# A change to a kernel

A Trainium2 kernel in Tile. Each change is traced through the code before it is run; then its result is given, and at the end why.

## The inputs

From the reference program:

~~~python
D_MODEL = 1024
BATCH = 1
SEQ = 512
DEPTH = 1
CHUNK = 128
RET_HEADS = 4
RET_DK = 128
RET_DV = 256
RET_QK_W = RET_HEADS * RET_DK
RET_V_W = RET_HEADS * RET_DV
SGU_GROUPS = 4
SGU_W = 1024
SGU_GW = SGU_W // SGU_GROUPS
D_FF = 2816
CONV_W = 3
ROPE_BASE = 10000.0
EPS = 1e-6
IN_SPLITS = (RET_QK_W, RET_QK_W, RET_V_W, RET_V_W, SGU_W, SGU_W, D_MODEL, D_MODEL)
IN_W = sum(IN_SPLITS)
kernel_name = "hybrid_retention_sgu_convffn_block"
_drawn_inputs = setup_inputs
def setup_inputs(seed: int = 0) -> dict:
    key = jax.random.key(seed)
    ks = jax.random.split(key, 20)
    f32 = jnp.float32
    nrm = lambda k, shape, s: jax.random.normal(k, shape, f32) * s
    gamma0 = 1.0 - 2.0 ** (-5.0 - np.arange(RET_HEADS, dtype=np.float32))
    logit0 = jnp.asarray(np.log(gamma0) - np.log1p(-gamma0), f32)
    return {
        "x": nrm(ks[0], (BATCH, SEQ, D_MODEL), 1.0),
        "g_pre_mix": 1.0 + nrm(ks[1], (D_MODEL,), 0.05),
        "w_in": nrm(ks[2], (D_MODEL, IN_W), D_MODEL ** -0.5),
        "ret_decay_logit": logit0[None, :] + nrm(ks[3], (2, RET_HEADS), 0.1),
        "sgu_ln_g": 1.0 + nrm(ks[4], (SGU_W,), 0.05),
        "sgu_ln_b": nrm(ks[5], (SGU_W,), 0.02),
        "w_spatial": nrm(ks[6], (SGU_GROUPS, CHUNK, CHUNK), CHUNK ** -0.5),
        "b_spatial": nrm(ks[7], (SGU_GROUPS, CHUNK), 0.02),
        "w_ret_o": nrm(ks[8], (RET_V_W, D_MODEL), RET_V_W ** -0.5),
        "w_sgu_o": nrm(ks[9], (SGU_W, D_MODEL), SGU_W ** -0.5),
        "w_out": nrm(ks[10], (D_MODEL, D_MODEL), D_MODEL ** -0.5),
        "g_post_mix": 1.0 + nrm(ks[11], (D_MODEL,), 0.05),
        "g_pre_ffn": 1.0 + nrm(ks[12], (D_MODEL,), 0.05),
        "w_up": nrm(ks[13], (D_MODEL, 2 * D_FF), D_MODEL ** -0.5),
        "conv_w": nrm(ks[14], (CONV_W, 2 * D_FF), CONV_W ** -0.5),
        "conv_b": nrm(ks[15], (2 * D_FF,), 0.02),
        "w_down": nrm(ks[16], (D_FF, D_MODEL), D_FF ** -0.5),
        "g_post_ffn": 1.0 + nrm(ks[17], (D_MODEL,), 0.05),
    }
def setup_inputs(seed=0):
    import zlib
    import numpy as np
    out = dict(_drawn_inputs(seed))
    spreads = {}
    factors = {'sgu_ln_b': 4.193, 'b_spatial': 4.633, 'conv_b': 3.396}
    for name, (base, spread) in spreads.items():
        noise = np.random.default_rng([zlib.crc32(name.encode()), seed]).standard_normal(out[name].shape)
        drawn = base * np.exp(spread * noise) if base else spread * noise
        out[name] = __import__('jax').numpy.asarray(drawn.astype(out[name].dtype))
    for name, factor in factors.items():
        out[name] = (out[name] * factor).astype(out[name].dtype)
    return out
~~~

## The kernel

This version passes the check below. Parts that the changes do not touch are left out, as marked.

~~~python
from contextlib import ExitStack
import numpy as np
import concourse.bass as bass
import concourse.tile as tile
from concourse import mybir
from concourse.masks import make_identity
from concourse._compat import with_exitstack
F32 = mybir.dt.float32
F32R = mybir.dt.float32r
AF = mybir.ActivationFunctionType
ALU = mybir.AluOpType
P = 128
D = 1024
S = 512
NT = S // P
KD = D // P
DFF = 2816
NF = DFF // P
H = 4
DK = 128
DV = 256
EPS = 1e-6
NW = 146
U0, GATE0, GATE1 = 32, 40, 72
LOOK = 4
NBLK = 66
WARM = 12
RES_OUT = 6
DOWN0 = NW - NF
DP = 9
WHOLE = NF - 2 * DP
EAGER = 7
UP0 = DOWN0 - 2 * NF
EARLY = 4
COUPLES = [(i, i + 1) for i in range(4, 20, 2)]
PRE, FFNG, LNG, LNB = 0, 8, 16, 24
CW, CB = 32, 32 + 3 * 2 * NF
DEC = CB + 2 * NF
NPAR = DEC + 8
@with_exitstack
def tile_block(ctx: ExitStack, tc, xT, x, wall, par, cs, wsp, bsp, gpost, gffn, out):
    nc = tc.nc
    sb = ctx.enter_context(tc.tile_pool(name="sb", bufs=1))
    pp = ctx.enter_context(tc.tile_pool(name="pp", bufs=8, space=bass.MemoryType.PSUM))
    dp_ = ctx.enter_context(tc.tile_pool(name="dp", bufs=1, space=bass.MemoryType.DRAM))
    uid = [0]
    def nm(s):
        uid[0] += 1
        return f"{s}_{uid[0]}"
    def blk(dt=F32, n="blk", shape=(P, S)):
        return sb.tile(list(shape), dt, tag="blk", bufs=NBLK, name=nm(n))
    pads = {"hi192": 16, "lo64": 32}
    def pad(n):
        if n in pads:
            const("pad_" + n, [P, pads.pop(n)])
    def hi192(n, dt=F32R):
        pad("hi192")
        return sb.tile([P, S], dt, tag="hi192", bufs=5, name=nm(n))
    def lo64(n, dt=F32R):
        pad("lo64")
        return sb.tile([P, S], dt, tag="lo64", bufs=5, name=nm(n))
    def tmp(n="tmp", shape=(P, S)):
        return sb.tile(list(shape), F32, tag="tmp", bufs=6, name=nm(n))
    def halves(n):
        return [blk(n=n), blk(n=n)]
    def small(n, w, bufs=2):
        return sb.tile([P, w], F32, tag=n, bufs=bufs, name=nm(n))
    def ps(shape=(P, S)):
        return pp.tile(list(shape), F32, tag="ps", name=nm("ps"))
    def const(n, shape):
        return sb.tile(list(shape), F32, tag=n, bufs=1, name=n)
    def copy(o, i):
        return nc.scalar.activation(out=o, in_=i, func=AF.Copy)
    def as32(t):
        return t.bitcast(F32)
    def split(hi, lo, src):
        copy(hi, src)
        nc.vector.tensor_sub(lo, src, as32(hi))
    RES1 = NW - 22 - 44
    RES0 = RES1 - RES_OUT
    FORMS = ("B11", "B21", "T1", "T2", "T3", "T4", "B22")
    units = []
    i = 0
    while i < NW:
        pair = [(f, i) for f in FORMS]
        if U0 <= i < GATE0:
            units += pair
            i += 2
        elif GATE0 <= i < GATE1:
            units += pair[:4] + [("blk", i + 2)] + pair[4:] + [("blk", i + 3)]
            i += 4
        elif i == UP0 + 2 * COUPLES[0][0]:
            for a, b in COUPLES:
                pair = [(f, UP0 + 2 * a) for f in FORMS]
                units += pair[:4] + [("blk", UP0 + 2 * b)] + pair[4:] + [("blk", UP0 + 2 * b + 1)]
            i = UP0 + 2 * COUPLES[-1][1] + 2
        elif i == DOWN0:
            for _ in range(2):
                pairs = [[("q", i + j), ("t", i + j)] for j in range(DP)]
                whole = [[("blk", i + DP)], [("blk", i + DP + 1)]]
                for u in pairs[:4] + whole[:1] + pairs[4:6] + whole[1:] + pairs[6:] if i == DOWN0 else pairs + whole:
                    units += u
                i += DP + WHOLE // 2
        else:
            units.append(("blk", i))
            i += 1
    w_ready, w_pos, w_held, w_raw = {}, [0, 0], [0], {}
    def raw_tile():
        return sb.tile([P, 1024], F32, tag="raw", bufs=4, name=nm("raw"))
    AT_64, AT_192 = 16, 48
    def slot(n, at=0, w=1024):
        return sb.tile([P, 1088], F32R, tag="w4", bufs=9, name=nm(n))[:, at : at + w]
    def w_block(i):
        raw = raw01[i] if i < 2 else raw_tile()
        resident = RES0 <= i < RES1
        if i > 1:
            nc.sync.dma_start(raw, wall[i])
        if resident:
            hi, lo = [], []
            for c in range(2):
                h_, l_ = blk(F32R, "wh"), blk(F32R, "wl")
                split(h_, l_, raw[:, c * S : (c + 1) * S])
                hi.append(h_)
                lo.append(l_)
        else:
            at = AT_192 if i >= DOWN0 else AT_64 if UP0 <= i < UP0 + EARLY else 0
            hi, lo = slot("wh", at), slot("wl", at)
            if i < 2:
                first_blocks(i, hi, lo, raw)
            else:
                with behind():
                    split(hi, lo, raw)
        return hi, lo
    def w_form(form, i):
        if form == "B11":
            a, b = raw_tile(), raw_tile()
            nc.sync.dma_start(a, wall[i])
            nc.sync.dma_start(b, wall[i + 1])
            w_raw["B11"], w_raw["B12"] = a[:, :S], a[:, S:]
            w_raw["B22"], w_raw["B21"] = b[:, :S], b[:, S:]
        elif form == "T1":
            t = raw_tile()
            w_raw["T1"], w_raw["T2"], w_raw["T3"], w_raw["T4"] = t[:, :S], t[:, S:], w_raw["B12"], t[:, S:]
            nc.vector.tensor_add(w_raw["T1"], w_raw["B11"], w_raw["B12"])
            nc.vector.tensor_add(w_raw["T3"], w_raw["B12"], w_raw["B22"])
            nc.gpsimd.tensor_tensor(out=w_raw["T2"], in0=w_raw["T1"], in1=w_raw["B22"], op=ALU.add)
        elif form == "T4":
            nc.gpsimd.tensor_tensor(out=w_raw["T4"], in0=w_raw["T2"], in1=w_raw["B21"], op=ALU.add)
        w = slot("wf", 0, 1088)
        lo, hi = w[:, AT_64 : AT_64 + S], w[:, S + AT_192 : 2 * S + AT_192]
        split(hi, lo, w_raw[form])
        return hi, lo
    def w_down(form, i):
        if form == "q":
            raw = w_raw["q"] = raw_tile()
            nc.sync.dma_start(raw, wall[i])
            raw = raw[:, : 3 * 256]
        else:
            b, raw = w_raw["q"], raw_tile()
            two = "p (n c) -> p n c"
            nc.vector.tensor_tensor(
                out=raw[:, :512].rearrange(two, n=2), in0=b[:, :512].rearrange(two, n=2),
                in1=b[:, None, 768:].to_broadcast([P, 2, 256]), op=ALU.add,
            )
            nc.vector.tensor_add(raw[:, 512:768], raw[:, :256], b[:, 256:512])
            nc.vector.tensor_add(raw[:, 768:], raw[:, 512:768], b[:, 512:768])
        w = 768 if form == "q" else 1024
        at = 0 if form == "q" and (i - DOWN0) % (DP + WHOLE // 2) < 2 else AT_192
        hi, lo = slot("dh", at, w), slot("dl", at, w)
        split(hi, lo, raw)
        return hi, lo
    def w_unit(u):
        return w_block(u[1]) if u[0] == "blk" else (w_down if u[0] in "qt" else w_form)(*u)
    def w_size(u):
        return 2 if u[0] in ("blk", "q", "t") else 1
    def w_get(look=LOOK):
        i = w_pos[0]
        w_pos[0] += 1
        room = 2 * look + (2 if w_size(units[i]) == 2 else 0)
        n = sum(w_size(u) for u in units[i : w_pos[1]])
        while w_pos[1] < len(units) and (w_pos[1] <= i or n + w_size(units[w_pos[1]]) <= max(room, 9 if look == LOOK else 0)):
            u = units[w_pos[1]]
            w_ready[w_pos[1]] = w_unit(u)
            w_pos[1] += 1
            n += w_size(u)
        return w_ready.pop(i)
    def mm3(o, ah, al, bh, bl, start, stop, skip=False):
        nc.tensor.matmul(o, ah, bh, start=start, stop=False, skip_group_check=skip)
        nc.tensor.matmul(o, ah, bl, start=False, stop=False, skip_group_check=skip)
        nc.tensor.matmul(o, al, bh, start=False, stop=stop, skip_group_check=skip)
    part = const("part", [P, NPAR])
    raw01 = [raw_tile() for _ in range(2)]
    x01 = [tmp("xT") for _ in range(2)]
    T0, T1 = slice(0, 256), slice(256, 512)
    PIECES = slice(0, P), slice(P, S), slice(S, 2 * S)
    HALVES = slice(0, S), slice(S, 2 * S)
# ... lines 197 to 207 left out
    warm = blk(n="warm", shape=(P, P))
    nc.vector.memset(warm, 0.0)
    w16 = warm.bitcast(mybir.dt.bfloat16)
    copy(wact, warm[:, 0:16])
    def col(i):
        return part[:, i : i + 1]
    xh, xl, xg = [], [], {}
    def x_high(k, t, f):
        return nc.scalar.activation(out=xh[k][:, f], in_=t[:, f], func=AF.Copy, scale=col(PRE + k))
    def load_x(k):
        xh.append(blk(F32R, "xh"))
        xl.append(blk(F32R, "xl"))
        if k < 2:
            return x01[k]
        t = tmp("xT")
        nc.sync.dma_start(t, xT[k])
        with behind():
            x_high(k, t, slice(0, S))
        return t
    def x_low(k, t, f=slice(0, S)):
        return nc.vector.scalar_tensor_tensor(
            out=xl[k][:, f], in0=t[:, f], scalar=col(PRE + k), in1=as32(xh[k][:, f]), op0=ALU.mult, op1=ALU.subtract
        )
    lasts = []
    def behind():
        both = ExitStack()
        for ins in lasts:
            both.enter_context(tc.issue_after(ins))
        return both
    def first_blocks(i, hi, lo, raw):
        last = {}
        def w_high(f, eng=copy):
            return eng(hi[:, f], raw[:, f])
        def w_low(f):
            return nc.vector.tensor_sub(lo[:, f], raw[:, f], as32(hi[:, f]))
        a, b, c = PIECES
        steps = (
            (x_high, 0, x01[0], T0), (w_high, a, nc.vector.tensor_copy), (w_high, b), (w_low, a), (w_low, b),
            (x_low, 0, x01[0], T0), (x_high, 0, x01[0], T1), (x_low, 0, x01[0], T1), (w_high, c), (w_low, c),
        ) if i == 0 else (
            (x_high, 1, x01[1], slice(0, S)), (x_low, 1, x01[1]),
            (w_high, HALVES[0]), (w_low, HALVES[0]), (w_high, HALVES[1]), (w_low, HALVES[1]),
        )
        for f, *args in steps:
            last[f] = tc.keep_in_program_order(f(*args))
        lasts[:] = last[w_high].ins, last[w_low].ins
    def x_scaled(k, t):
        xg[k] = blk(n="xg")
        nc.scalar.activation(out=xg[k], in_=t, func=AF.Copy, scale=col(PRE + k))
# ... lines 257 to 272 left out
        wh, wl = w_get(1 if k < 4 else LOOK)
# ... lines 274 to 289 left out
    def x_forms(k, a=None, b=None, forms=forms):
        a, b = a or xg[k], b or xg[k + 4]
        s_ = blk(n="xs")
        nc.vector.tensor_sub(s_[:, T0], a[:, T1], b[:, T1])
        nc.vector.tensor_sub(s_[:, T1], s_[:, T0], a[:, T0])
        nc.vector.tensor_sub(a[:, T0], a[:, T0], a[:, T1])
        nc.vector.tensor_add(a[:, T1], b[:, T0], s_[:, T1])
        for names, s_ in (("S1", "S2"), s_), (("S3", "S4"), a):
            h_, l_ = blk(F32R, "sh"), blk(F32R, "sl")
            split(h_, l_, s_)
            for n, t in zip(names, (T0, T1)):
                forms[n].append((h_[:, t], l_[:, t]))
# ... lines 302 to 306 left out
    def rsqrt(o, v, scale, w):
        t = small("rs", 16, 4)
        nc.gpsimd.tensor_scalar(
            out=t[:, :w], in0=v, scalar1=scale, scalar2=EPS, op0=ALU.mult, op1=ALU.add
        )
        nc.gpsimd.tensor_tensor(out=o, in0=t[:, :w], in1=nhalf[:, :w], op=ALU.pow)
# ... lines 313 to 348 left out
    raw = []
    for m in range(8):
        t = blk(n="qkraw")
        if m % 2:
            nc.vector.tensor_copy(t, qk[m])
        else:
            copy(t, qk[m])
        raw.append(t)
    rb = ps()
    for t in range(NT):
        nc.tensor.matmul(
            rb[:, t * P : (t + 1) * P],
            rstd[:, t : t + 1].to_broadcast([P, P]),
            ident,
            start=True,
            stop=True,
        )
    rbc = blk(n="rbc")
# ... lines 367 to 373 left out
    def iota(o, pattern, base, mult):
        nc.gpsimd.iota(
            o, pattern=pattern, base=base, channel_multiplier=mult,
            allow_small_or_imprecise_dtypes=True,
        )
    (dp, dn), (xp, xn) = halves("dd"), halves("xx")
    def clip(o, i, op):
        v.tensor_scalar(out=o, in0=i, scalar1=0.0, scalar2=None, op0=op)
# ... lines 382 to 397 left out
    def powers(o, p, n, h):
        v.tensor_scalar(out=o, in0=p, scalar1=lg[:, h : h + 1], scalar2=None, op0=ALU.mult)
        v.scalar_tensor_tensor(
            out=o, in0=n, scalar=lg[:, 4 + h : 5 + h], in1=o, op0=ALU.mult, op1=ALU.add
        )
        nc.scalar.activation(out=o, in_=o, func=AF.Exp)
        return o
    def rotary(m):
        a, b = blk(n="rot"), tmp("rb")
        v.tensor_mul(a, raw[m], cosr)
        v.tensor_mul(b[0:64], raw[m][64:128], sinr[64:128])
        v.tensor_mul(b[64:128], raw[m][0:64], sinr[0:64])
        v.tensor_add(a, a, b)
        return a
    def parts(src, n, held=True):
        h_, l_ = (hi192(n), lo64(n)) if held else (blk(F32R, n), blk(F32R, n))
        split(h_, l_, src)
        return h_, l_
    hd = {}
    def prep(h):
        k = rotary(4 + h)
        kp = parts(k, "k")
        q = rotary(h)
        qp = parts(q, "q", False)
        xi = powers(tmp("xi"), xp, xn, h)
        v.tensor_mul(q, q, xi)
        hd[h] = [qp, kp, parts(q, "qx"), k]
    def k_rows(h):
        k = hd[h][3]
        p = ps()
        for t in range(NT):
            nc.tensor.transpose(p[:, t * P : (t + 1) * P], k[:, t * P : (t + 1) * P], ident)
        kt = tmp("kt")
        v.tensor_mul(
            kt.rearrange("p (t d) -> p t d", t=NT),
            p.rearrange("p (t d) -> p t d", t=NT),
            zt[:, h, :, None].to_broadcast([P, NT, P]),
        )
        hd[h][3] = parts(kt, "kz")
    def t_group():
        acc = [ps() for _ in range(NT)]
        for kp in range(4):
            wh, wl = w_get()
            for t in range(NT):
                c = slice(t * P, (t + 1) * P)
                for kk in range(2):
                    k = 2 * kp + kk
                    f = slice(kk * S, (kk + 1) * S)
                    nc.tensor.matmul(acc[t], xh[k][:, c], wh[:, f], start=k == 0, stop=False)
                    nc.tensor.matmul(acc[t], xh[k][:, c], wl[:, f], start=False, stop=False)
                    nc.tensor.matmul(acc[t], xl[k][:, c], wh[:, f], start=False, stop=k == KD - 1)
            yield acc
    vh, vl = {}, {}
    def v_evac(acc, nh):
        for t in range(NT):
            h_, l_ = blk(F32R, "vh"), blk(F32R, "vl")
            nc.scalar.activation(out=h_, in_=acc[t], func=AF.Copy, scale=rstd[:, t : t + 1])
            v.scalar_tensor_tensor(
                out=l_, in0=acc[t], scalar=rstd[:, t : t + 1], in1=as32(h_),
                op0=ALU.mult, op1=ALU.subtract,
            )
            vh[t, nh], vl[t, nh] = h_, l_
    prep(0)
    for acc in t_group():
        pass
    v_evac(acc, 0)
    o_sb = {}
    mv = const("mv", [P, NT, H, 2])
    orstd = const("orstd", [P, H, NT])
    def scores(h):
# ... lines 468 to 470 left out
        for c in range(2):
            s = ps()
            n = slice(c * 256, (c + 1) * 256)
            for i in range(2):
                m = slice((2 * c + i) * P, (2 * c + i + 1) * P)
                mm3(s[:, i * 256 : (i + 1) * 256], kh[:, m], kl[:, m], qh[:, n], ql[:, n], True, True)
            m = tmp("sm")
            v.scalar_tensor_tensor(
# ... lines 479 to 482 left out
    def states(h):
        nh, e = h // 2, slice((h % 2) * DV, (h % 2 + 1) * DV)
        kh, kl = hd[h][3]
        s = ps()
        for d in range(2):
            for i in range(2):
                t = 2 * d + i
                c = slice(t * P, (t + 1) * P)
                mm3(s[:, d * DV : (d + 1) * DV], kh[:, c], kl[:, c], vh[t, nh][:, e], vl[t, nh][:, e],
                    i == 0, i == 1)
        return parts(s, "st", False)
    def values(h, sm, st):
        nh, e = h // 2, slice((h % 2) * DV, (h % 2 + 1) * DV)
        xh_, xl_ = hd[h][2]
        for n2 in range(2):
            o = ps()
            for nn in range(2):
                n = 2 * n2 + nn
                oo = o[:, nn * DV : (nn + 1) * DV]
                for i in range(2):
                    c = slice(i * 256 + nn * P, i * 256 + (nn + 1) * P)
                    t = 2 * n2 + i
                    mm3(oo, sm[n2][0][:, c], sm[n2][1][:, c], vh[t, nh][:, e], vl[t, nh][:, e],
                        i == 0, False)
                c = slice(n * P, (n + 1) * P)
                d = slice((1 - n2) * DV, (2 - n2) * DV)
                mm3(oo, xh_[:, c], xl_[:, c], st[0][:, d], st[1][:, d], False, True)
            for nn in range(2):
                n = 2 * n2 + nn
                oo = o[:, nn * DV : (nn + 1) * DV]
                if (n, nh) not in o_sb:
                    o_sb[n, nh] = blk(n="o")
                bs = small("bs", 6, 4)
# ... lines 516 to 528 left out
    srstd = const("srstd", [P, NT])
    def sv_evac(acc, nh):
        for t in range(NT):
            z = blk(n="sv")
            nc.scalar.activation(
                out=z, in_=acc[t], func=AF.Gelu_apprx_tanh, scale=rstd[:, t : t + 1]
            )
            v.bn_stats(out=sst[:, t, nh, :], in_=z)
            svz[t, nh] = z
        if nh == 1:
            for t in range(NT):
                v.bn_aggr(out=smv[:, t, :], in_=sst[:, t].rearrange("p a b -> p (a b)"))
            rsqrt(srstd, smv[:, :, 1], 1.0, NT)
    def sv_norm():
        for t in range(NT):
            for q in range(2):
                z = svz[t, q]
                v.tensor_scalar(
                    out=z, in0=z, scalar1=smv[:, t, 0:1], scalar2=srstd[:, t : t + 1],
                    op0=ALU.subtract, op1=ALU.mult,
                )
    ogh, ogl = [], []
    def transposed(src, hi, lo):
        for f in range(4):
            p = ps()
            for t in range(NT):
                nc.tensor.transpose(p[:, t * P : (t + 1) * P], src[t][:, f * P : (f + 1) * P], ident)
            h_, l_ = blk(F32R, "gh"), blk(F32R, "gl")
            split(h_, l_, p)
            hi.append(h_)
            lo.append(l_)
    def g_evac(acc, nh):
        for t in range(NT):
            g = tmp("g")
            nc.scalar.activation(out=g, in_=acc[t], func=AF.Silu, scale=rstd[:, t : t + 1])
            v.tensor_mul(o_sb[t, nh], o_sb[t, nh], g)
        if nh == 0:
            transposed([o_sb[t, nh] for t in range(NT)], ogh, ogl)
# ... lines 567 to 581 left out
    for h in range(H):
        gen = t_group()
        k_rows(h)
        sm = scores(h)
        acc = next(gen)
        st = states(h)
        next(gen)
        if h + 1 < H:
            prep(h + 1)
        values(h, sm, st)
        for _ in gen:
            pass
        (v_evac, sv_evac, sv_evac, g_evac)[h](acc, (1, 0, 1, 0)[h])
    ones, one = blk(F32R, "ones", (P, P)), blk(n="one", shape=(P, P))
    nc.gpsimd.memset(one, 1.0)
    copy(ones, one)
    nc.sync.dma_start(wst, wsp)
    wst_parts = blk(F32R, "wsth"), blk(F32R, "wstl")
    split(*wst_parts, wst)
    rws = lo64("rws", F32)
    for n, acc in enumerate(t_group()):
        if n < 2:
            for k in (n + 2, n + 6):
                t = tmp("xT")
                nc.gpsimd.dma_start(t, xT[k])
                x_scaled(k, t)
            x_forms(n + 2)
    sv_norm()
    g_evac(acc, 1)
    turned = last_turn()
    def f_block(ah, al, n, between=None):
        wh, wl = w_get()
        o = ps()
        for k in range(n):
            if between and k == n // 2:
                between()
            c = slice(k * P, (k + 1) * P)
            mm3(o, wh[:, c], wl[:, c], ah[k], al[k], k == 0, k == n - 1)
        return o
    class Pair:
        def __init__(self, func, alloc, a=None, scale=None):
            self.func, self.t, self.scale = func, [alloc(), alloc()], scale
            self.h, self.l, self.forms = a or (xh, xl, forms)
            self.b = [ps() for _ in range(3)]
        def product(self, b, act, first, w=None):
            wh, wl = w or w_get()
            o = self.b[b][:, T0]
            for k in range(4):
                c = slice(k * P, (k + 1) * P)
                h_, l_ = act(k)
                for n, (w_, a_) in enumerate(((wh, h_), (wh, l_), (wl, h_))):
                    nc.tensor.matmul(
                        o, w_[:, c], a_, start=first and k == n == 0, stop=k == 3 and n == 2,
                        skip_group_check=True,
                    )
            return o
        def x(self, first, t):
            return lambda k: (self.h[first + k][:, t], self.l[first + k][:, t])
        def s(self, n):
            return lambda k: self.forms[n][k]
        def part1(self):
            c0, c1 = self.t
            o = self.product(0, self.x(0, T0), True)
            copy(c0[:, T0], o)
            o = self.product(1, self.x(4, T0), True)
            v.tensor_add(c0[:, T0], o, c0[:, T0])
            self.product(2, self.s("S1"), True)
            o = self.product(0, self.s("S2"), False)
            copy(c1[:, T0], o)
            if self.scale is not None:
                v.tensor_mul(c0[:, T0], c0[:, T0], self.scale[:, T0])
        def part2(self):
            c0, c1 = self.t
            o = self.product(0, self.s("S3"), False)
            copy(c1[:, T1], o)
            v.tensor_sub(c1[:, T1], self.b[2][:, T0], c1[:, T1])
            self.w = w_get(), w_get()
        def part3(self):
            c0, c1 = self.t
            o = self.product(0, self.x(4, T1), False, self.w[0])
            if self.scale is None:
                copy(c0[:, T1], o)
            else:
                v.tensor_mul(c0[:, T1], o, self.scale[:, T1])
                nc.scalar.activation(out=c0, in_=c0, func=self.func)
            o = self.product(2, self.s("S4"), False, self.w[1])
            v.tensor_sub(c1[:, T0], o, c1[:, T0])
            if self.scale is not None:
                v.tensor_mul(c1, c1, self.scale)
                nc.scalar.activation(out=c1, in_=c1, func=self.func)
    bst = lo64("bst", F32)
    nc.gpsimd.dma_start(bst, bsp.rearrange("g p -> (g p)")[None, :].to_broadcast([P, S]))
    uT, late = [], None
    U_HOMES = [lambda: lo64("u", F32), lambda: hi192("u", F32)] + [lambda: blk(n="u")] * 2 + [lambda: hi192("u", F32)] * 4
    for j in range(KD // 2):
        p = Pair(AF.Gelu_apprx_tanh, lambda: U_HOMES.pop()(), None, rbc)
        with tc.issue_after(turned) if j == 0 else ExitStack():
            p.part1()
        if late:
            late.part3()
        p.part2()
        late = p
        uT += p.t
    yh, yl = [], []
    def mix(j):
        gs = slice((j // 2) * P, (j // 2 + 1) * P)
        add = tmp("add", (P, P))
        v.scalar_tensor_tensor(
            out=add, in0=rws[:, gs], scalar=col(LNB + j), in1=bst[:, gs],
            op0=ALU.mult, op1=ALU.add,
        )
        o = ps()
        for t in range(NT):
            nc.tensor.matmul(
                o[:, t * P : (t + 1) * P],
                svz[t, j // 4][:, (j % 4) * P : (j % 4 + 1) * P],
                wst[:, gs],
                start=True,
                stop=True,
            )
        m = tmp("mix")
        v.scalar_tensor_tensor(
            out=m.rearrange("p (t q) -> p t q", t=NT),
            in0=o.rearrange("p (t q) -> p t q", t=NT),
            scalar=col(LNG + j),
            in1=add[:, None, :].to_broadcast([P, NT, P]),
            op0=ALU.mult,
            op1=ALU.add,
        )
        v.tensor_mul(uT[j], m, uT[j])
# ... lines 712 to 715 left out
    def gated_pair(ah, al, late=None):
        p = Pair(AF.Sigmoid, lambda: tmp("sig"), None, rbc)
        p.part1()
        if late:
            late.part3()
        o = [f_block(ah, al, KD)]
        p.part2()
        o.append(f_block(ah, al, KD, p.part3))
        return zip(o, p.t)
    r = []
    for j in range(KD // 2):
        for o, t in gated_pair(ogh, ogl, late if j == 0 else None):
            b = (lo64("r", F32) if j == 0 else hi192("r", F32) if j < 3 else blk(n="r"))
            v.tensor_mul(b, o, t)
            r.append(b)
# ... lines 731 to 733 left out
    for j in range(KD // 2):
        for i, (o, t) in enumerate(gated_pair(yh, yl)):
            v.tensor_mul(t, o, t)
            nc.gpsimd.tensor_tensor(out=t, in0=t, in1=r[2 * j + i], op=ALU.add)
            h_, l_ = blk(F32R, "mh"), blk(F32R, "ml")
            split(h_, l_, t)
            mh.append(h_)
            ml.append(l_)
    def bcast(src, n):
        t = halves(n)
        for i in range(2):
            nc.gpsimd.dma_start(t[i], src[None, i * S : (i + 1) * S].to_broadcast([P, S]))
        return t
    class Down:
        def __init__(self, ah, al, nk, res):
            self.a, self.nk, self.res = (ah, al), nk, res
            self.acc = [[ps(), ps()] for _ in range(NT)]
            for k in range(nk - res):
                wh, wl = w_get()
                for t in range(NT):
                    for n in range(2):
                        f = slice(n * S, (n + 1) * S)
                        self.mms(t, k, n, wh[:, f], wl[:, f])
            self.held = [w_get() for _ in range(res)]
        def mms(self, t, k, n, bh, bl):
            c = slice(t * P, (t + 1) * P)
            ah, al = self.a[0][k][:, c], self.a[1][k][:, c]
            o = self.acc[t][n]
            nc.tensor.matmul(o, ah, bh, start=k == 0, stop=False)
            nc.tensor.matmul(o, ah, bl, start=False, stop=False)
            nc.tensor.matmul(o, al, bh, start=False, stop=k == self.nk - 1)
        def finish(self, t, n):
            for i, (wh, wl) in enumerate(self.held):
                self.mms(t, self.nk - self.res + i, n, wh[n], wl[n])
            return self.acc[t][n]
    def mean_square(q, i, p):
        j = tmp("junk")
        nc.scalar.activation(out=j, in_=p, func=AF.Square, scale=D ** -0.5, accum_out=q[:, i : i + 1])
    def row_scale(q):
        s_, o = small("qs", 1, 4), small("qr", 1, 4)
        v.scalar_tensor_tensor(
            out=s_, in0=q[:, 0:1], scalar=EPS, in1=q[:, 1:2], op0=ALU.add, op1=ALU.add
        )
        nc.gpsimd.tensor_tensor(out=o, in0=s_, in1=nhalf[:, 0:1], op=ALU.pow)
        return o
# ... lines 779 to 781 left out
    x1 = [[dp_.tile([P, S], F32, tag=f"x1_{t}{n}", name=f"x1_{t}{n}") for n in range(2)] for t in range(NT)]
    for k in range(KD):
        h2h.append(blk(F32R, "h2h"))
        h2l.append(blk(F32R, "h2l"))
    def norms(t, acc):
        xt = halves("x1")
        for n in range(2):
# ... lines 789 to 831 left out
    def h2_rows(t, pf):
        for k in range(KD):
            if t == 0 and k % 2 == 0:
                h2.append(halves("h2"))
            at = (k % 2) * 256 + (t % 2) * P
            nc.scalar.activation(
                out=h2[k // 2][t // 2][:, at : at + P], in_=pf[k], func=AF.Copy, scale=col(FFNG + k)
            )
    early_w, early_o = [], []
    def early(e, q):
        if q == 0:
            early_w.append(w_get(1))
            early_o.append(ps())
        wh, wl = early_w[e]
        f = slice(q * 256, (q + 1) * 256)
        for k in range(KD):
            c = slice(k * P, (k + 1) * P)
            mm3(early_o[e][:, f], wh[:, c], wl[:, c], h2h[k][:, f], h2l[k][:, f], k == 0, k == KD - 1)
    dn_ = Down(mh, ml, KD, RES_OUT)
    zs = {}
    for t in range(NT):
        acc = [dn_.finish(t, 0)]
        if t > 1:
            turn(t - 2, zs[t - 2])
        acc.append(dn_.finish(t, 1))
        zs[t] = norms(t, acc)
    early(0, 0)
    rows2, _ = turn(2, zs[2])
# ... lines 860 to 867 left out
    def conv(o, m):
# ... lines 869 to 872 left out
        v.scalar_tensor_tensor(
            out=c[:, 1:S], in0=o[:, 0 : S - 1], scalar=col(CW + 3 * m), in1=c[:, 1:S],
            op0=ALU.mult, op1=ALU.add,
        )
        v.scalar_tensor_tensor(
            out=c[:, 0 : S - 1], in0=o[:, 1:S], scalar=col(CW + 3 * m + 2), in1=c[:, 0 : S - 1],
            op0=ALU.mult, op1=ALU.add,
        )
        return c
    def gated(ca, cb):
        nc.scalar.activation(out=ca, in_=ca, func=AF.Gelu_apprx_tanh)
        gp.append(blk(n="gp"))
        v.tensor_mul(gp[-1], ca, cb)
    def two_parts(t):
        h_, l_ = blk(F32R, "fh"), blk(F32R, "fl")
        split(h_, l_, t)
        return h_, l_
    firsts = []
    def down_forms(j):
        a, b = gp[2 * j], gp[2 * j + 1]
        if j > 1:
            first = blk(F32R, "fa")
            first = first[:, T0], first[:, T1]
        else:
            if j == 0:
                firsts.extend((hi192("fa"), lo64("fa")))
            first = [t[:, (T0, T1)[j]] for t in firsts]
        split(*first, a[:, T0])
        s_ = blk(n="fs")
        v.tensor_sub(s_[:, T0], a[:, T1], b[:, T1])
        v.tensor_sub(s_[:, T1], s_[:, T0], a[:, T0])
        v.tensor_sub(a[:, T0], a[:, T0], a[:, T1])
        v.tensor_add(a[:, T1], b[:, T0], s_[:, T1])
        sh, sl = two_parts(s_)
        forms_ = dict(zip(("A11", "S1", "S2"), (first, (sh[:, T0], sl[:, T0]), (sh[:, T1], sl[:, T1]))))
        if j > 1:
            for (h_, l_), n in ((two_parts(b), ("A12", "A22")), (two_parts(a), ("S3", "S4"))):
                forms_.update((n, (h_[:, t], l_[:, t])) for n, t in zip(n, (T0, T1)))
        else:
            for (h_, l_), parts_ in (
                ((hi192("fh"), lo64("fl")), (("A12", b, T0), ("S4", a, T1))),
                ((blk(F32R, "fh"), blk(F32R, "fl")), (("S3", a, T0), ("A22", b, T1))),
            ):
                for (n, src, t), to in zip(parts_, (T0, T1)):
                    forms_[n] = h_[:, to], l_[:, to]
                    split(*forms_[n], src[:, t])
        dforms.append(forms_)
    def tile_done(i, o):
        gated(*(conv(t, 2 * i + s_) for s_, t in enumerate(o)))
        if i < COUPLES[-1][1]:
            if i in (7, 11, 13, 17):
                down_forms(len(dforms))
        elif len(dforms) < EAGER:
            down_forms(len(dforms))
    def h2_forms(k):
        (a0, a1), (b0, b1) = h2[k // 2], h2[k // 2 + 2]
        s1, s2 = blk(n="xs"), blk(n="xs")
        v.tensor_sub(s1, a1, b1)
        v.tensor_sub(s2, s1, a0)
        v.tensor_sub(a0, a0, a1)
        v.tensor_add(b0, b0, s2)
        for n, s_ in (("S1", s1), ("S2", s2), ("S3", a0), ("S4", b0)):
            h_, l_ = blk(F32R, "sh"), blk(F32R, "sl")
            split(h_, l_, s_)
            h2forms[n] += [(h_[:, t], l_[:, t]) for t in (T0, T1)]
    couples = dict(COUPLES)
    i = 0
    while i < NF:
        if i in couples:
            p = Pair(None, lambda: tmp("c"), (h2h, h2l, h2forms))
            p.part1()
            o = [f_block(h2h, h2l, KD)]
            p.part2()
            o.append(f_block(h2h, h2l, KD, p.part3))
            tile_done(i, p.t)
            tile_done(i + 1, o)
            i += 2
        else:
            o = []
            for e in (2 * i, 2 * i + 1):
                o.append(early_o[e] if e < EARLY else f_block(h2h, h2l, KD))
            tile_done(i, o)
            for k in {0: (0,), 1: (2,)}.get(i, ()):
                h2_forms(k)
            i += 1
    UNITS = (("q", 0, "A11"), ("q", 2, "A12"), ("q", 1, "S4"), ("t", 0, "S1"), ("t", 2, "S2"), ("t", 1, "S3"), ("t", 3, "A22"))
    M1, M2, M3, M5, M6, M7, M4, M8 = range(8)
    whole = []
    def products(m, j, steps={}, look=LOOK):
        for n, (unit, at, act) in enumerate(UNITS):
            if n in (0, 3):
                wh, wl = w_get(look)
            if j == 0:
                m[n] = ps()
            f = slice(at * 256, (at + 1) * 256)
            ah, al = dforms[j][act]
            for t in range(2):
                c = slice(t * P, (t + 1) * P)
                o = m[n][:, t * 256 : (t + 1) * 256]
                for i, (a_, w_) in enumerate(((ah, wh), (ah, wl), (al, wh))):
                    nc.tensor.matmul(
                        o, a_[:, c], w_[:, f], start=j == t == i == 0,
                        stop=j == DP - 1 and i == 2 and n not in (M2, M3, M4), skip_group_check=True,
                    )
            steps.get(n, lambda: None)()
    def add_whole(m, t, gs, ws, last=False):
        c = slice(t * P, (t + 1) * P)
        for n, b in enumerate(((M2, M3), (M4, M8))[t // 2]):
            o = m[b][:, (t % 2) * 256 : (t % 2 + 1) * 256]
            for g, (wh, wl) in zip(gs, ws):
                for k in range(2):
                    f = slice(k * S + n * 256, k * S + (n + 1) * 256)
                    ah, al = whole[2 * g + k]
                    for i, (a_, w_) in enumerate(((ah, wh), (ah, wl), (al, wh))):
                        nc.tensor.matmul(
                            o, a_[:, c], w_[:, f], start=b == M8 and t == 2 and g == k == i == 0,
                            stop=last and g == gs[-1] and k == 1 and i == 2, skip_group_check=True,
                        )
    m = {}
    m[M8] = ps()
    late = list(range(EAGER, DP))
    c11, c12, c21, c22 = c4 = hi192("c", F32), lo64("c", F32), blk(n="c"), blk(n="c")
    e1, e3, uu, yy = tmp("e1"), tmp("e3"), tmp("uu"), tmp("yy")
    def after6():
        v.tensor_add(uu, m[M6], e1)
        v.tensor_sub(c12, m[M5], uu)
        v.tensor_add(c12, c12, e3)
    def after7():
        v.tensor_add(e1, m[M7], uu)
        v.tensor_sub(yy, m[M5], e1)
        v.tensor_add(c22, c22, yy)
    steps = {
        M1: lambda: copy(e1, m[M1]),
        M2: lambda: v.tensor_add(c11, m[M2], e1),
        M3: lambda: copy(e3, m[M3]),
        M6: after6, M7: after7,
        M4: lambda: v.tensor_add(c21, m[M4], e1),
    }
    for j in range(DP):
        if j < WHOLE:
            whole.append(two_parts(gp[2 * DP + j]))
        if j in (1, 5):
            down_forms(late.pop(0))
        products(m, j, *((steps, LOOK - 1) if j == DP - 1 else ()))
        if j in (3, 5):
            w = w_get()
            for t in range(NT):
                add_whole(m, t, [j // 2 - 1], [w], j == 5)
            if j == 5:
                copy(c22, m[M8])
    gpf = []
    qn = [small("q", 4, 4) for _ in range(NT)]
    zg = []
    def first_share(t):
        zg.append(blk(n="zg"))
        for i in range(2):
            src = c4[2 * (t // 2) + i][:, (t % 2) * 256 : (t % 2 + 1) * 256]
            j = tmp("junk")
            nc.scalar.activation(out=j[:, :256], in_=src, func=AF.Square, scale=D ** -0.5, accum_out=qn[t][:, 2 + i : 3 + i])
            v.tensor_mul(zg[t][:, i * 256 : (i + 1) * 256], src, gpf[0][:, i * 256 : (i + 1) * 256])
        v.tensor_add(qn[t][:, 0:1], qn[t][:, 2:3], qn[t][:, 3:4])
# ... lines 1034 to 1036 left out
    def token(t):
        if not ww:
            ww.extend([w_get(), w_get()])
        xt = halves("x1")
        for n in range(2):
            nc.sync.dma_start(xt[n], x1[t][n])
        add_whole(m, t, (0, 1), ww, True)
        z, zs_ = blk(n="z"), blk(n="zs")
        last, ahead[:] = list(ahead), []
        for i, (b, e) in enumerate((((M2, e1), (M3, xx)), ((M4, uu), (M8, yy)))[t // 2]):
            f, h_ = slice((t % 2) * 256, (t % 2 + 1) * 256), slice(i * 256, (i + 1) * 256)
            s_ = v.tensor_add(z[:, h_], m[b][:, f], e[:, f])
# ... lines 1049 to 1052 left out
            if i == 0:
                v.tensor_mul(zs_[:, h_], z[:, h_], gpf[1][:, h_])
                v.scalar_tensor_tensor(
                    out=qn[t][:, 0:1], in0=qn[t][:, 2:3], scalar=EPS, in1=qn[t][:, 0:1], op0=ALU.add, op1=ALU.add
                )
        sc = small("qr", 1, 4)
# ... lines 1059 to 1062 left out
        v.tensor_add(s_2, qn[t][:, 0:1], qn[t][:, 3:4])
        nc.gpsimd.tensor_tensor(out=sc, in0=s_2, in1=nhalf[:, 0:1], op=ALU.pow)
        v.tensor_mul(zs_[:, h_], z[:, h_], gpf[1][:, h_])
        if last:
# ... lines 1067 to 1069 left out
    def rows(t, xt, zs_, sc, which):
        zt = (zg[t], zs_)
        for i, (a, b) in enumerate(((0, 512), (512, 768), (768, 1024)) if t == NT - 1 else ((0, 512), (512, 1024))):
            if a // S in which:
                f = slice(a % S, a % S + b - a)
                o = zt[a // S][:, f]
                v.scalar_tensor_tensor(
                    out=o, in0=o, scalar=sc, in1=xt[a // S][:, f], op0=ALU.mult, op1=ALU.add
                )
                (nc.sync, nc.scalar)[i % 2].dma_start(out[t, :, a:b], o)
    def after6():
        v.tensor_add(uu, m[M6], e1)
        v.tensor_sub(xx, m[M5], uu)
        token(0)
    def after7():
        v.tensor_add(uu, m[M7], uu)
        v.tensor_sub(yy, m[M5], uu)
    steps = {M1: lambda: copy(e1, m[M1]), M6: after6, M7: after7}
    for j in range(DP):
        products(m, j, steps if j == DP - 1 else {})
        if j == 0:
            gpf.extend((hi192("gpf", F32), lo64("gpf", F32)))
            for i in range(2):
                nc.gpsimd.dma_start(gpf[i], gffn[None, i * S : (i + 1) * S].to_broadcast([P, S]))
        if 1 < j < 2 + NT:
            first_share(j - 2)
    m[M8] = ps()
    for t in (2, 1, 3):
        token(t)
    rows(*ahead, (0, 1))
def _parts(a, n, w):
    k = a.shape[0] // P
    return a.reshape(k, P, n, w).transpose(2, 1, 0, 3).reshape(n, P, k * w)
def _rows(a):
    return a.reshape(a.shape[0] // P, P, a.shape[1])
def _pairs(a):
    return a.reshape(4, 2, P, S).transpose(0, 2, 1, 3).reshape(4, P, 2 * S)
def _inter(a, b):
    return np.stack([a, b], 1).reshape(2 * a.shape[0], *a.shape[1:])
def _two(a):
    b = _parts(a, 8, P).reshape(4, 2, P, 2, S)
    return np.stack([
        np.concatenate([b[:, 0, :, 0], b[:, 1, :, 0]], -1), np.concatenate([b[:, 1, :, 1], b[:, 0, :, 1]], -1),
    ], 1)
def _up(a):
    for i, _ in COUPLES:
        b, c = a[2 * i].reshape(P, 2, S), a[2 * i + 1].reshape(P, 2, S)
        a[2 * i : 2 * i + 2] = np.stack([
            np.concatenate([b[:, 0], c[:, 0]], -1), np.concatenate([c[:, 1], b[:, 1]], -1),
        ])
    return a
def _gates(a, w):
    return np.concatenate([_two(a), _parts(w, 8, P).reshape(4, 2, P, 1024)], 1).reshape(16, P, 1024)
def _quads(a):
    b = a.reshape(DP, 2, P, 2, 256)
    return np.concatenate([b[:, 0, :, 0], b[:, 1, :, 1], b[:, 1, :, 0], b[:, 0, :, 1]], -1)
def _down(a):
    r = 2 * DP * P
    return np.concatenate([
        p for n in range(2) for c in [a[:, n * S : (n + 1) * S]]
        for p in (_quads(c[:r]), c[r:].reshape(WHOLE // 2, 2, P, S).transpose(0, 2, 1, 3).reshape(-1, P, 1024))
    ])
def _cols(a):
    return np.ascontiguousarray(a.reshape(-1, P).T)
def _rope():
    half = DK // 2
    inv = (1.0 / (np.float32(10000.0) ** (np.arange(half, dtype=np.float32) / np.float32(half)))).astype(np.float32)
    ang = (np.arange(S, dtype=np.float32)[None, :] * inv[:, None]).astype(np.float32).astype(np.float64)
    c, s = np.cos(ang), np.sin(ang)
    return np.stack([np.concatenate([c, c]), np.concatenate([s, -s])]).astype(np.float32)
def kernel(**inputs):
# ... lines 1141 to 1179 left out
    args = [
        nc.dram_tensor(n, a.shape, mybir.dt.from_np(a.dtype), kind="ExternalInput").ap()
        for n, a in arrays.items()
    ]
    o = nc.dram_tensor("out", (NT, P, D), F32, kind="ExternalOutput").ap()
# ... lines 1185 to 1189 left out
~~~

## The check

Each version is built for the chip and then run in the instruction-level simulator with its race detector on. The run must end, and the outputs must be finite and agree with the reference within bounds. A version can fail by a data race, a semaphore race, a deadlock, NaN or inf, wrong values, a read of memory that it has not written, or a refusal by the build. The simulator fills memory that was never written with NaN and refuses most reads of bytes that still belong to an earlier tile. Tile gives a tile its slot at its first write; tiles of one tag take their slots in the order in which the code first writes them, while other ready work may be reordered; a deadlock over slots is found when the kernel is built. The race detector takes semaphore waits and drains, with what follows from them, as order. Queue order serves between TensorE's matmuls and transposes, except in the row-tile case below; on another engine it does not order a compute instruction's write after an earlier compute instruction's read, whatever the distance. It also counts as data races, when nothing orders them, two engines on one PSUM bank and 32-partition quadrant, reads included; two matmuls from different row tiles of one tiling mode into one bank and quadrant; and two Pool instructions in which different Q7 cores both read or both write the same 16 partitions, the cores being counted from each operand's start partition. A wait on an engine's compute instruction covers its earlier compute instructions. Most reads of SBUF or PSUM bytes last written under another tensor's name are refused, padding included.

## Change 1, to the kernel above

~~~diff
--- before.py
+++ after.py
@@ -84,7 +84,7 @@
     while i < NW:
         pair = [(f, i) for f in FORMS]
         if U0 <= i < GATE0:
-            units += pair
+            units += [pair[n] for n in (0, 2, 3, 1, 4, 5, 6)] if i == U0 else pair
             i += 2
         elif GATE0 <= i < GATE1:
             units += pair[:4] + [("blk", i + 2)] + pair[4:] + [("blk", i + 3)]
@@ -143,11 +143,14 @@
             w_raw["T1"], w_raw["T2"], w_raw["T3"], w_raw["T4"] = t[:, :S], t[:, S:], w_raw["B12"], t[:, S:]
             nc.vector.tensor_add(w_raw["T1"], w_raw["B11"], w_raw["B12"])
             nc.vector.tensor_add(w_raw["T3"], w_raw["B12"], w_raw["B22"])
-            nc.gpsimd.tensor_tensor(out=w_raw["T2"], in0=w_raw["T1"], in1=w_raw["B22"], op=ALU.add)
+            eng = nc.vector if i < GATE0 or i == UP0 + 2 * COUPLES[0][0] else nc.gpsimd
+            eng.tensor_tensor(out=w_raw["T2"], in0=w_raw["T1"], in1=w_raw["B22"], op=ALU.add)
         elif form == "T4":
-            nc.gpsimd.tensor_tensor(out=w_raw["T4"], in0=w_raw["T2"], in1=w_raw["B21"], op=ALU.add)
+            eng = nc.vector if i < GATE0 else nc.gpsimd
+            eng.tensor_tensor(out=w_raw["T4"], in0=w_raw["T2"], in1=w_raw["B21"], op=ALU.add)
         w = slot("wf", 0, 1088)
-        lo, hi = w[:, AT_64 : AT_64 + S], w[:, S + AT_192 : 2 * S + AT_192]
+        at = S + (AT_64 if i < GATE0 and (form, i) != ("B11", U0) else AT_192)
+        lo, hi = w[:, AT_64 : AT_64 + S], w[:, at : at + S]
         split(hi, lo, w_raw[form])
         return hi, lo
     def w_down(form, i):
@@ -639,15 +642,20 @@
             return lambda k: (self.h[first + k][:, t], self.l[first + k][:, t])
         def s(self, n):
             return lambda k: self.forms[n][k]
-        def part1(self):
+        def part1(self, apart=False):
             c0, c1 = self.t
+            def second():
+                o = self.product(1, self.x(4, T0), True)
+                v.tensor_add(c0[:, T0], o, c0[:, T0])
             o = self.product(0, self.x(0, T0), True)
             copy(c0[:, T0], o)
-            o = self.product(1, self.x(4, T0), True)
-            v.tensor_add(c0[:, T0], o, c0[:, T0])
+            if not apart:
+                second()
             self.product(2, self.s("S1"), True)
             o = self.product(0, self.s("S2"), False)
             copy(c1[:, T0], o)
+            if apart:
+                second()
             if self.scale is not None:
                 v.tensor_mul(c0[:, T0], c0[:, T0], self.scale[:, T0])
         def part2(self):
@@ -676,7 +684,7 @@
     for j in range(KD // 2):
         p = Pair(AF.Gelu_apprx_tanh, lambda: U_HOMES.pop()(), None, rbc)
         with tc.issue_after(turned) if j == 0 else ExitStack():
-            p.part1()
+            p.part1(j == 0)
         if late:
             late.part3()
         p.part2()
@@ -887,16 +895,13 @@
         h_, l_ = blk(F32R, "fh"), blk(F32R, "fl")
         split(h_, l_, t)
         return h_, l_
-    firsts = []
     def down_forms(j):
         a, b = gp[2 * j], gp[2 * j + 1]
-        if j > 1:
+        if j != 1:
             first = blk(F32R, "fa")
             first = first[:, T0], first[:, T1]
         else:
-            if j == 0:
-                firsts.extend((hi192("fa"), lo64("fa")))
-            first = [t[:, (T0, T1)[j]] for t in firsts]
+            first = hi192("fa")[:, T0], lo64("fa")[:, T0]
         split(*first, a[:, T0])
         s_ = blk(n="fs")
         v.tensor_sub(s_[:, T0], a[:, T1], b[:, T1])
@@ -905,7 +910,7 @@
         v.tensor_add(a[:, T1], b[:, T0], s_[:, T1])
         sh, sl = two_parts(s_)
         forms_ = dict(zip(("A11", "S1", "S2"), (first, (sh[:, T0], sl[:, T0]), (sh[:, T1], sl[:, T1]))))
-        if j > 1:
+        if j != 1:
             for (h_, l_), n in ((two_parts(b), ("A12", "A22")), (two_parts(a), ("S3", "S4"))):
                 forms_.update((n, (h_[:, t], l_[:, t])) for n, t in zip(n, (T0, T1)))
         else:
@@ -991,7 +996,7 @@
     m = {}
     m[M8] = ps()
     late = list(range(EAGER, DP))
-    c11, c12, c21, c22 = c4 = hi192("c", F32), lo64("c", F32), blk(n="c"), blk(n="c")
+    c11, c12, c21, c22 = c4 = hi192("c", F32), lo64("c", F32), hi192("c", F32), lo64("c", F32)
     e1, e3, uu, yy = tmp("e1"), tmp("e3"), tmp("uu"), tmp("yy")
     def after6():
         v.tensor_add(uu, m[M6], e1)
~~~

### Trace

**Step 1. The hunks, in order.**
- `units`: the pair at U0 = 32 becomes B11, T1, T2, B21, T3, T4, B22.
- `w_form`: T2 (and T4 for i < 40) moves from Pool to VectorE. The `hi` offset in a w4 tile becomes 528 or 560.
- `part1(apart)`: the product into `b[1]` and its add come last.
- U loop: `apart` is true only for j = 0.
- `down_forms`: j = 0 takes the all-blk path. j = 1 takes its own hi192/lo64 pair for `first`.
- `c4`: c21 and c22 move from tag blk to hi192 and lo64.

**Step 2. Does the unit order match consumption at j = 0?** `part1` now calls w_get for x(0), S1, S2, x(4). That takes B11, T1, T2, B21, as listed. `part2` takes T3, then T4 and B22. Raw sources: "B11" sets all four blocks and "T1" computes T1 and the in-place T3. B21 is still `b[:, S:]`, which nothing overwrites before T4 reads it. This closes.

**Step 3. PSUM in the reordered `part1`.** Bank b[0]: x(0) with start, read by `copy(c0...)`, then S2 without start, which accumulates. Bank b[1] is started alone and later; b[2] is separate. c0 is copied, added to, then scaled, because `second()` stands before the `self.scale` multiply. The values are the same.

**Step 4. VectorE for T2 and T4.** The inputs are fp32 SBUF tiles, all starting at partition 0, so the quadrant hazard that the Trainium skill describes for two SBUF inputs does not arise. T4 overwrites the T2 half after the T2 split. Those are accesses to one tile, from which the waits are generated. Legal.

**Step 5. w4 offsets.** `lo` is 16..528. `hi` is 528..1040 or 560..1072, inside 1088 and disjoint from `lo`. `split` writes exactly what the matmul reads.

**Step 6. hi192 and lo64, 5 slots each.** Old hi192: fa, fh (j 0), fh (j 1), c11, gpf = 5. New: fa, fh (j 1), c11, c21, gpf = 5. lo64 likewise: fa, fl, c12, c22, gpf. c22 is written at j = 5, before c12, which only alters the order. This fits as before.

**Step 7. Tag blk, 66 slots: what does j = 0 now hold?** Old j = 0: sh, sl and one (fh, fl) pair = 4 kept, since `first` and the other pair lay in hi192/lo64. New j = 0: fa 1, sh and sl 2, `two_parts(b)` 2, `two_parts(a)` 2 = 7. j = 1 keeps 4. Each j ≥ 2 keeps 7. Growth is 3 from i = 7 onward. The two blk tiles saved, c21 and c22, are first written only at the end of j = 5 and in j = 8 of the down loop. So the saving comes late; the question is whether the growth fits before it.

**Step 8. The up phase.** h2h and h2l hold 16; the h2forms hold 16 until couple (18, 19).
- i = 7: 32 + 8 gp = 40; after `down_forms(0)`, 40 − 2 + 7 = 45.
- i = 11: 49, then 51 after j = 1.
- i = 13: 53, then 58 after j = 2.
- i = 17: 62; j = 3 adds fa, fs, sh, sl = 66, fs leaves, and the two b parts ask for 67.

Is that a deadlock? The matmuls of couple (18, 19) read h2forms, write PSUM and evacuate into tag tmp; none needs a blk slot or the j = 3 forms. They can run ahead, and their last reads free the 16 h2forms tiles. Only a delay.
- i = 19: 51 + 2 = 53, then 58 after j = 4.
- i = 20: 59, then 64 after j = 5, peak 65.
- i = 21: h2h and h2l go; 49, then 54 after j = 6.

**Step 9. The first down loop.** Start: forms 0..6 hold 7 + 4 + 35 = 46, gp14..gp21 hold 8, total 54.
- j = 0: `whole` adds 2 and gp18 leaves: 55.
- j = 1: 56; `down_forms(7)` leaves 61.
- j = 2, 3: 62, 63.
- j = 5: `down_forms(8)`: fa 64, fs 65, sh 66, sl 67.

The old count here: 60, then 64 with sl, 63 without fs, 65 with the b parts, 64 without b, 66 with the a parts. Exactly 66, so the constant agrees with this counting. Old c22 then made 66 and c21 a 67th; that one could wait, because the second loop's j = 0 can use the seven banks other than M4's and release sh and sl of forms 0.

**Step 10. Can the new demand wait in the same way?** All nine forms plus `whole` need 7 + 4 + 49 + 8 = 68 tiles. The second loop reads every form again, and `token` reads `whole` again through `add_whole(m, t, (0, 1), ww, True)`. So first-pass reads release nothing. What could run early in the second loop? PSUM has 8 banks: M1..M7 plus `m[M8] = ps()`. Only M8's bank frees independently, after `copy(c22, m[M8])`.

Take the most generous reordering. The second loop's M1 product for j = 0 takes that bank and reads A11, which frees fa of forms 0. sl of j = 8 takes its slot, and fs leaves. Now bl of j = 8 must be written while these are held: forms 0 without fa 6, forms 1 4, forms 2..7 42, `whole` 8, fa/sh/sl of j = 8 3, bh and bl 2, gp16 and gp17 2. That is 67 against 66.

**Step 11. Could more be freed first?** In the first loop, j = 8 could finish M1 (A11) and M5, M6 (S1, S2). `copy(e1, m[M1])` frees one bank and `uu` frees M6's; M5 stays for `after7`. Two more banks allow the second loop's M2 and M3 for j = 0. They read A12 and S4, whose tiles also hold A22 and S3, so neither is released. The next unit, M5, finds no bank: M2, M3, M7, M4 of the first loop need A12, S4, S3, A22 of j = 8, which need bl and the a parts. With w4 at 9 slots, j = 8's two pairs (4) and the second loop's first two pairs (4) leave 1, so the second loop's j = 1 weights, needing 2, cannot come either. The cycle closes: bl waits for a blk slot, the slot for the second loop, the second loop for a bank, the bank for bl.

**Step 12. Unseen lines.** `conv`, `norms`, `turn` and others are partly left out; any blk tile they keep alive only raises the count. Nothing there can end the life of `dforms` or `whole` before the printed second-loop reads.

**Step 13. Weighing.** The U-phase changes and the c4 move hold up. Moving j = 0's forms into blk with 66 slots left as they were makes the nine forms and `whole` need 68, and even the best reordering gives back one. A slot deadlock at build time is expected, before any simulation.

Verdict before the run: it deadlocks (chance of passing: 5 in 100).

### Result

The version deadlocked.

~~~text
DeadlockException: Deadlock detected!
Tile dl_1354_8029 (needed by I-8031, InstTensorTensor from kernel.py::78) is waiting for a slot of tag 'w4' of pool 'sb' (bufs=9); all of that tag's slots are held by dh_1341_7895, dh_1344_7921, dh_1347_7951, dh_1350_7977, dh_1353_8028, dl_1342_7896, dl_1345_7922, dl_1348_7952, dl_1351_7978.
Tile raw_1381_8146 (needed by I-8147, InstDMACopy from kernel.py::159) is waiting for a slot of tag 'raw' of pool 'sb' (bufs=4); all of that tag's slots are held by raw_1352_8026, raw_1363_8071, raw_1366_8079, raw_1372_8106.
Tile ps_1371_8099 (needed by I-8100, InstMatmult from kernel.py::978) is waiting for a slot of tag 'ps' of pool 'pp' (bufs=8); all of that tag's slots are held by ps_1273_7402, ps_1274_7409, ps_1278_7424, ps_1279_7431, ps_1280_7438, ps_1281_7445, ps_1369_8085, ps_1370_8092.
Tile fl_1328_7773 (needed by I-7775, InstTensorTensor from kernel.py::78) is waiting for a slot of tag 'blk' of pool 'sb' (bufs=66); all of that tag's slots are held by fa_1109_6505, fa_1175_6945, fa_1212_7166, fa_1231_7261, fa_1250_7356, fa_1284_7456, fa_1323_7760, fh_1007_5838, fh_1009_5842, fh_1011_5846, fh_1074_6279, fh_1078_6285, fh_1111_6513, fh_1113_6517, fh_1115_6521, fh_1177_6953, fh_1179_6957, fh_1181_6961, fh_1214_7174, fh_1216_7178, fh_1218_7182, fh_1233_7269, fh_1235_7273, fh_1237_7277, fh_1252_7364, fh_1254_7368, fh_1256_7372, fh_1267_7385, fh_1282_7452, fh_1286_7464, fh_1288_746 [cut]
If the tiles on a line above must be live at the same time, raise bufs= for their tag or give some of them another tag.
  line 1190, in kernel: with tile.TileContext(nc) as tc:
~~~

## Trying a fix

Steps 10 and 11 found it: `fl_1328` is the low b part of forms 8, refused all 66 `blk` slots (list cut); `ps_1371` is the second loop waiting for a bank. The repair must return three `blk` tiles, so forms 0 resume packed `hi192`/`lo64` halves.

~~~diff
--- before.py
+++ after.py
@@ -896,11 +896,14 @@
         split(h_, l_, t)
         return h_, l_
+    firsts = []
     def down_forms(j):
         a, b = gp[2 * j], gp[2 * j + 1]
-        if j != 1:
+        if j > 1:
             first = blk(F32R, "fa")
             first = first[:, T0], first[:, T1]
         else:
-            first = hi192("fa")[:, T0], lo64("fa")[:, T0]
+            if j == 0:
+                firsts.extend((hi192("fa"), lo64("fa")))
+            first = [t[:, (T0, T1)[j]] for t in firsts]
         split(*first, a[:, T0])
         s_ = blk(n="fs")
@@ -911,5 +914,5 @@
         sh, sl = two_parts(s_)
         forms_ = dict(zip(("A11", "S1", "S2"), (first, (sh[:, T0], sl[:, T0]), (sh[:, T1], sl[:, T1]))))
-        if j != 1:
+        if j > 1:
             for (h_, l_), n in ((two_parts(b), ("A12", "A22")), (two_parts(a), ("S3", "S4"))):
                 forms_.update((n, (h_[:, t], l_[:, t])) for n, t in zip(n, (T0, T1)))
~~~

Forms 0 keep four blk tiles, so building forms 8 peaks at 66, and c21 and c22 stay outside blk. The new risk is hi192 and lo64: shared fa, two fh or fl and two c tiles fill all five slots, so gpf is a sixth. It can wait for the second loop's j = 0 products to release forms 0's pair, before `first_share` needs it. Left-out users of these tags and the untested simulation remain risks. Chance of passing: 85 in 100.

The patched version passed the check.

The run confirms that the build orders and the simulation passes; it was not run on a chip. The patch cures the fault, giving up j = 0's all-`blk` forms and j = 1's own `first` pair; the `c4` move stays. "must return three `blk` tiles" is too strong: step 10's count, with forms 0's `fa` released early, goes from 67 at bl to 68 once gp17 has left and the two a parts come, so by that count two tiles back would do. That smaller repair was not run. Raising `NBLK` is another place, its SBUF space untested.

## Why change 1 failed

The rule that decides the case is that a tile gets its slot at its first write and gives it up only after its last use. The second down loop and `token` read every `dforms` entry and `whole` pair again, so first-loop reads free none. Before the change, `hi192` and `lo64` held what amounts to three of j = 0's tiles, and forms plus `whole` made 65, within `NBLK = 66`.

On a chip. The build stops while the instructions are being ordered, so no program exists and nothing reaches a chip.

The trace in hindsight. The forecast was right; steps 9 and 10 carry the count that decided it, and the cycle that step 11 names is the one in the message. Step 10's "Only M8's bank frees independently" is false: M1's bank was freed as well, since j = 8's A11 was already written.

Step 11 is false in "`uu` frees M6's" and "Two more banks allow the second loop's M2 and M3". Only M1's and M8's banks were freed. `uu` is first written after `e3` in tag tmp, and `copy(e3, m[M3])` needs j = 8's blocked S4, so M6's bank likely stayed held for that reason. The second loop got two banks, for M1 and M2, and stopped at M3, not at M5. The cycle is unaffected.

Step 8's delay at i = 17 was indeed no deadlock. Step 1 overstates one hunk: T2 moves to VectorE only for i < 40 and for the first couple, and stays on Pool otherwise. The edits of steps 2 to 5 ran in the patched version and passed together with the `c4` move, none of them tested alone.

Step 6's five slots per tag describe the failing version. With `firsts` back, each tag has a sixth user, and `gpf` can take the slot that forms 0's pair leaves after the second loop's j = 0 products.

To carry over. When tiles move into a tag whose slots are already nearly all taken, add up everything still to be read by a later loop, then subtract only the releases that free PSUM banks and first-write order really allow.
